# A change to a kernel

A Trainium2 kernel in raw Bass. Each change is traced through the code before it is run; then its result is given, and at the end why.

## The inputs

From the reference program:

~~~python
D_MODEL = 1024
BATCH = 1
SEQ = 256
DEPTH = 1
POOL_WIDTH = 512
POOL_WINDOWS = (2, 4, 8, 16)
POOL_GROUPS = len(POOL_WINDOWS)
POOL_GROUP_WIDTH = POOL_WIDTH // POOL_GROUPS
N_HEADS = 8
HEAD_DIM = 64
ATTN_WIDTH = N_HEADS * HEAD_DIM
N_IDX_HEADS = 4
IDX_DIM = 64
IDX_SCALE = (IDX_DIM ** -0.5) * (N_IDX_HEADS ** -0.5)
ATTN_SCALE = HEAD_DIM ** -0.5
TOPK_MAX = 256
Q_BLOCK = 128
REL_BUCKETS = 32
REL_MAX_DIST = 128
N_BRANCHES = 2
N_EXPERTS = 32
TOP_K_EXPERTS = 4
D_FF = D_MODEL
SWIGLU_LIMIT = 7.0
SWIGLU_ALPHA = 1.702
RMS_EPS = 1e-5
NEG_BIG = -1e30
SPLIT_SIZES = (POOL_WIDTH, ATTN_WIDTH, ATTN_WIDTH, ATTN_WIDTH,
               N_IDX_HEADS * IDX_DIM, IDX_DIM, N_IDX_HEADS, N_BRANCHES * D_MODEL)
D_IN = sum(SPLIT_SIZES)
kernel_name = "hybrid_pool_dsa_gated_moe_block"
_drawn_inputs = setup_inputs
def setup_inputs(seed: int = 0) -> dict:
    key = jax.random.key(seed)
    ks = jax.random.split(key, 20)
    f32 = jnp.float32
    nrm = lambda k, shape, sc: jax.random.normal(k, shape, f32) * sc
    return {
        "x": nrm(ks[0], (BATCH, SEQ, D_MODEL), 1.0),
        "mix_norm": 1.0 + nrm(ks[1], (DEPTH, D_MODEL), 0.02),
        "w_in": nrm(ks[2], (DEPTH, D_MODEL, D_IN), D_MODEL ** -0.5),
        "pool_w": nrm(ks[3], (DEPTH, POOL_GROUPS, POOL_GROUP_WIDTH, POOL_GROUP_WIDTH), POOL_GROUP_WIDTH ** -0.5),
        "pool_scale": 1.0 + nrm(ks[4], (DEPTH, POOL_WIDTH), 0.1),
        "w_branch_pool": nrm(ks[5], (DEPTH, POOL_WIDTH, D_MODEL), POOL_WIDTH ** -0.5),
        "w_branch_attn": nrm(ks[6], (DEPTH, ATTN_WIDTH, D_MODEL), ATTN_WIDTH ** -0.5),
        "rel_bias": nrm(ks[7], (REL_BUCKETS, N_HEADS), 0.5),
        "w_out": nrm(ks[8], (DEPTH, D_MODEL, D_MODEL), D_MODEL ** -0.5),
        "ffn_norm": 1.0 + nrm(ks[9], (DEPTH, D_MODEL), 0.02),
        "w_router": nrm(ks[10], (DEPTH, D_MODEL, N_EXPERTS), D_MODEL ** -0.5),
        "b_router": nrm(ks[11], (DEPTH, N_EXPERTS), 0.01),
        "w1": nrm(ks[12], (DEPTH, N_EXPERTS, D_MODEL, 2 * D_FF), D_MODEL ** -0.5),
        "b1": nrm(ks[13], (DEPTH, N_EXPERTS, 2 * D_FF), 0.01),
        "w2": nrm(ks[14], (DEPTH, N_EXPERTS, D_FF, D_MODEL), D_FF ** -0.5),
        "b2": nrm(ks[15], (DEPTH, N_EXPERTS, D_MODEL), 0.01),
        "final_norm": 1.0 + nrm(ks[16], (D_MODEL,), 0.02),
    }
def setup_inputs(seed=0):
    import zlib
    import numpy as np
    out = dict(_drawn_inputs(seed))
    spreads = {}
    factors = {'b1': 8.0, 'b2': 8.0, 'final_norm': 2.854}
    for name, (base, spread) in spreads.items():
        noise = np.random.default_rng([zlib.crc32(name.encode()), seed]).standard_normal(out[name].shape)
        drawn = base * np.exp(spread * noise) if base else spread * noise
        out[name] = __import__('jax').numpy.asarray(drawn.astype(out[name].dtype))
    for name, factor in factors.items():
        out[name] = (out[name] * factor).astype(out[name].dtype)
    return out
~~~

## The kernel

This version passes the check below. Parts that the changes do not touch are left out, as marked.

~~~python
import concourse.bass as bass
from concourse import mybir
from contextlib import ExitStack
import math
import numpy as np
P = 128
SEQ, D = 256, 1024
TB = SEQ // P
KD = D // P
HALF = 512
POOL_WINDOWS = (2, 4, 8, 16)
NH, DH = 8, 64
# ... lines 13 to 15 left out
NE, TOPE = 32, 4
F = D
# ... lines 18 to 20 left out
SLOTS = 64
ROUNDS = SEQ // SLOTS
# ... lines 23 to 26 left out
SLOT = 2048
FRING = 7
PIECE = SLOT // 2
# ... lines 30 to 33 left out
STEPS = 12
CHUNK = 2 * SLOT
# ... lines 36 to 38 left out
GROUP = 4
PAIRS = NE // 2
TURNS = GROUP * CHUNKS // ERING
K_ID, K_TRI, K_ONE, K_IOTA, K_FOLD, K_BAND = 0, 128, 256, 384, 448, 488
N_CONST = K_BAND + 12 * 128
R_MASK, R_COMB, R_COUNT = 5, 9, 11
def hybrid_block(nc, x, mix_cols, w_in, pool_w, pool_scale, w_bp, w_ba, rel_bias, w_out,
                 ffn_norm, ffn_cols, w_router, b_router, w12, b1, b2, final_norm, consts, bucket_hot, out):
# ... lines 47 to 51 left out
    with ctx:
        def sem(name):
            return ctx.enter_context(nc.semaphore(name))
        base = -(-nc.sbuf_base // 64) * 64
        floats = (nc.sbuf_usable_end - base) // 4
        ctx.enter_context(nc.sbuf_tensor("arena", [P, (nc.sbuf_usable_end - nc.sbuf_base) // 4 - 32], f32))
        top = [0]
        def at(name, off, n, dt=f32, parts=P):
            assert off + n <= floats, (name, off + n, floats)
            return nc.alloc_sbuf_tensor_at(name, [parts, n], dt, offset=base + 4 * off)[:, :]
        def new(name, n, dt=f32):
            off = top[0]
            top[0] = off + -(-n // 8) * 8
            return at(name, off, n, dt)
        hs = new("hs", TB * D).rearrange("p (b d) -> p b d", b=TB)
        cst = new("cst", K_BAND)
# ... lines 68 to 75 stand in the diff
        mcol = new("mcol", KD)
        pscale = new("pscale", 4)
        wiT = new("wiT", SEQ)[DI:DI + NIH, :]
        wi = new("wi", TB * NIH).rearrange("p (b i) -> p b i", b=TB)
        stat = new("stat", 64)
        sq, var, std, rstd = stat[:, 0:4], stat[:, 4:6], stat[:, 6:8], stat[:, 8:10]
        lsum, linv, nlmax, warm = stat[:, 10:12], stat[:, 12:14], stat[:, 14:16], stat[:, 16:18]
        hmax, nhmax, hsum, hinv = (stat[:, 20 + 4 * i:24 + 4 * i].rearrange("p (r b) -> p r b", r=2) for i in range(4))
        m8 = stat[:, 40:48]
        o_xs = top[0]
        xs = new("xs", TB * D).rearrange("p (b d) -> p b d", b=TB)
        o1 = top[0]
        r1 = new("r1", 7680)
        qT = r1[:, 0:1024].rearrange("p (b t) -> p b t", b=4)
        kT = r1[:, 1024:2048].rearrange("p (b t) -> p b t", b=4)
        qiT = r1[:, 2048:2560].rearrange("p (b t) -> p b t", b=2)
        kiT = r1[:, 2560:2816]
        relu = r1[:, 2816:3840].rearrange("p (r j s) -> p r j s", r=2, j=2)
        score = r1[:, 3840:4352].rearrange("p (b s) -> p b s", b=2)
        atth = at("atth", o1 + 2048, 1024, f32r).rearrange("p (g t) -> p g t", g=4)
        attl = at("attl", o1 + 3072, 1024, f32r).rearrange("p (g t) -> p g t", g=4)
        vv = r1[:, 4352:5376].rearrange("p (b c) -> p b c", b=2)
        logit = r1[:, 5376:6144].rearrange("p (r s) -> p r s", r=2)
        prob = r1[:, 6144:6912].rearrange("p (r s) -> p r s", r=2)
# ... lines 100 to 115 stand in the diff
        keepm = new("keepm", TB * SEQ).rearrange("p (b s) -> p b s", b=TB)
        poolw = new("poolw", 4 * P).rearrange("p (g d) -> p g d", g=4)
        o3 = top[0]
        r3 = new("r3", 3584)
        uu = r3[:, 0:1024].rearrange("p (b c) -> p b c", b=2)
        pooledT = r3[:, 1024:2048].rearrange("p (g t) -> p g t", g=4)
        band = r3[:, 2048:3584].rearrange("p (m t) -> p m t", t=P)
        mixh = at("mixh", o3, 1024, f32r).rearrange("p (g t) -> p g t", g=4)
        mixl = at("mixl", o3 + 2048, 1024, f32r).rearrange("p (g t) -> p g t", g=4)
        rt = r3[:, 2048:]
        lg = rt[:, 0:80].rearrange("p (b e) -> p b e", b=2)
        lgt = rt[:, 80:160].rearrange("p (b e) -> p b e", b=2)
        top8 = rt[:, 160:176].rearrange("p (b e) -> p b e", b=2)
        rep8 = rt[:, 176:192].rearrange("p (b e) -> p b e", b=2)
        emask = rt[:, 192:256].rearrange("p (b e) -> p b e", b=2)
        eexp = rt[:, 256:320].rearrange("p (b e) -> p b e", b=2)
        comb = rt[:, 320:386].rearrange("p (b e) -> p b e", b=2)
# ... lines 133 to 138 stand in the diff
        o_bias = top[0]
        bias = new("bias", NH * SEQ).rearrange("p (h s) -> p h s", h=NH)
        o_ring = top[0]
        ring = new("ring", FRING * SLOT).rearrange("p (r n) -> p r n", r=FRING)
        o_gates = top[0]
        gates = new("gates", TB * 2 * D).rearrange("p (i b c) -> p i b c", i=2, b=TB)
        skew = at("skew", o_gates, SEQ)[0:NH, :]
        o_split = top[0]
        wh = new("wh", LOOK * PIECE, f32r).rearrange("p (i n) -> p i n", i=LOOK)
        wl = new("wl", LOOK * PIECE, f32r).rearrange("p (i n) -> p i n", i=LOOK)
        o_hT = top[0]
# ... lines 150 to 155 stand in the diff
        row_dram = nc.dram_tensor("row_dram", (1, NH * SEQ), f32, kind="Internal").ap()
        skew_dram = nc.dram_tensor("skew_dram", (P, NH * SEQ), f32, kind="Internal").ap()
        ring_loaded = [sem(f"ring_loaded{i}") for i in range(FRING)]
        chunk_loaded = [sem(f"chunk_loaded{i}") for i in range(PLACES)]
        chunks_used = sem("chunks_used")
        high_ready, low_ready, piece_used = sem("high_ready"), sem("low_ready"), sem("piece_used")
        x_loaded = [sem(f"x_loaded{b}") for b in range(TB)]
# ... lines 163 to 165 left out
        router_loaded, b1_loaded, b2_loaded = sem("router_loaded"), sem("b1_loaded"), sem("b2_loaded")
# ... lines 167 to 188 left out
        counts_done = sem("counts_done")
        combT_done, combT_ready = sem("combT_done"), sem("combT_ready")
        count_ready = sem("count_ready")
        sel_ready = sem("sel_ready")
        pick_ready, gather_done, xgT_ready = sem("pick_ready"), sem("gather_done"), sem("xgT_ready")
        gpick_ready, gT_done, gT_ready = sem("gpick_ready"), sem("gT_done"), sem("gT_ready")
# ... lines 195 to 201 stand in the diff
        first = [
            (o_masks, END - ERING),
            (o_bias + 3 * CHUNK, END),
            (o_bias, END),
            (o_gates, END),
            (o_bias + CHUNK, END),
# ... lines 208 to 211 left out
            (o_xs, END - ERING),
        ]
        assert len(first) == PLACES and o_masks + SLOT == o3 and o_xs + SLOT == o1 and FRING == 7
        place = [at(f"place{i}", off, CHUNK) for i, (off, _) in enumerate(first)]
# ... lines 216 to 224 left out
        assert len({p[0] for p in slots}) == ERING
        gain_free = 2 * (1 + max(c for c, p in enumerate(plan) if first[p[0]][0] == o_masks))
# ... lines 227 to 234 left out
        def _(sp):
# ... lines 236 to 251 left out
            for w in (w_bp, w_ba, w_out):
                wk = w.rearrange("(k p) n -> p k n", p=P)
                for i in range(wk.shape[1] // 2):
                    load(use, wk[:, 2 * i:2 * i + 2, :], 2, D)
# ... lines 256 to 270 left out
            for c in range(END):
# ... lines 272 to 274 left out
                else:
                    sp.wait_ge(chunks_used, 2 * plan[c][2] + 2)
                chunk(c // CHUNKS, c % CHUNKS, place[plan[c][0]], chunk_loaded[plan[c][0]])
            def load_group(r, g):
                for c in range(GROUP * CHUNKS):
                    i = slots[c % ERING][0]
                    sp.wait_ge(chunks_used, (r * NE + g * GROUP) * STEPS + 2 * (c - ERING + 1))
                    chunk(g * GROUP + c // CHUNKS, c % CHUNKS, place[i], chunk_loaded[i])
            with sp.Fori(1, NE // GROUP) as g:
# ... lines 284 to 286 left out
            with sp.If(most > SLOTS):
                with sp.Fori(1, ROUNDS) as r:
                    with sp.Fori(0, NE // GROUP) as g:
                        load_group(r, g)
            for q in range(4):
                b, half = q // 2, slice(q % 2 * HALF, (q % 2 + 1) * HALF)
                sp.wait_ge(h_ready, 2 * TB + q + 1)
                sp.dma_start(out[b * P:(b + 1) * P, half], hs[:, b, half]).then_inc(out_saved, 16)
            sp.wait_ge(out_saved, 16 * 4)
        @block.gpsimd
        def _(pool):
# ... lines 298 to 304 left out
            pool.dma_start(skew_dram, row_dram.to_broadcast([P, NH * SEQ])).then_inc(skew_saved, 16)
            pool.wait_ge(skew_saved, 16)
            skewed = bass.AP(tensor=skew_dram.tensor, offset=P - 1, ap=[[NH * SEQ - 1, P], [SEQ, NH], [1, SEQ]])
            pool.dma_start(bias, skewed).then_inc(bias_loaded, 16)
            def causal(ready, t, b, fill, done):
                n = P * (b + 1)
                pool.wait_ge(ready, b + 1)
                nc.gpsimd.affine_select(out=t[:, b, 0:n], in_=t[:, b, 0:n], compare_op=ALU.is_ge, fill=fill,
                                        base=P * b, pattern=[[-1, n]], channel_multiplier=1).then_inc(done, 1)
# ... lines 314 to 316 left out
            pool.dma_start(gffn, ffn_norm.partition_broadcast(P)).then_inc(gffn_loaded, 16)
            pool.dma_start(wr, w_router.rearrange("(k p) e -> p k e", p=P)).then_inc(router_loaded, 16)
            pool.dma_start(br, b_router.partition_broadcast(P)).then_inc(router_loaded, 16)
            pool.dma_start(gcol, ffn_cols).then_inc(router_loaded, 16)
            causal(kept_ready, keepm, 1, NEG_BIG, keepm_ready)
            for n, q in enumerate(ORDER):
                half = slice(HALF * (q % 2), HALF * (q % 2 + 1))
                m = hs[:, q // 2, half]
# ... lines 325 to 331 stand in the diff
        @block.scalar
        def _(a):
            a.dma_start(cst, consts[:, 0:K_BAND]).then_inc(cst_loaded, 16)
            a.dma_start(mcol, mix_cols).then_inc(mcol_loaded, 16)
            def squares(i, order):
                for n, q in enumerate(order):
                    b, c = q // 2, q % 2
                    half = slice(c * HALF, (c + 1) * HALF)
# ... lines 340 to 343 left out
                    else:
                        a.wait_ge(scattered, 4 * PAIRS - 3 + n)
                    nc.scalar.activation(hs[:, b, half], YSUM[q][:, :] if i == 2 else xs[:, b, half], ACT.Square,
# ... lines 347 to 349 left out
            def root(i, b):
                a.wait_ge(var_ready, 2 * i + b + 1)
                nc.scalar.activation(std[:, b:b + 1], var[:, b:b + 1], ACT.Sqrt, scale=1.0 / D).then_inc(std_ready, 1)
            def fetch_root_table():
                nc.scalar.activation(warm[:, 0:1], warm[:, 1:2], ACT.Sqrt)
            def high(n):
# ... lines 356 to 359 left out
                nc.scalar.activation(piece_cols(wh[:, n % LOOK, :], n), ring_piece(n), ACT.Copy).then_inc(high_ready, 1)
            def normed_high():
                a.wait_ge(mcol_loaded, 16)
                for k in range(KD):
                    if k % 2 == 0:
                        a.wait_ge(tp_done, k // 2 + 1)
                    ins = nc.scalar.activation(hTh[:, k, :], bank[k // 2][:, (k % 2) * SEQ:(k % 2 + 1) * SEQ], ACT.Copy,
# ... lines 367 to 369 left out
            def merged_high(banks):
                for j in banks:
                    a.wait_ge(tp_done, 4 + j + 1)
                    nc.scalar.activation(hTh[:, 2 * j:2 * j + 2, :],
                                         bank[j][:, :].rearrange("p (k t) -> p k t", k=2), ACT.Copy).then_inc(tp_high, 1)
            def indexer_operands():
                a.wait_ge(piece_used, P_Q)
                for half in (slice(0, DI), slice(DI, 2 * DI)):
                    nc.scalar.activation(kiT[half, :], bank[5][0:DI, 0:SEQ], ACT.Copy).then_inc(idx_ready, 1)
                nc.scalar.activation(wiT, bank[5][DI:DI + NIH, 0:SEQ], ACT.Copy).then_inc(idx_ready, 1)
                nc.scalar.activation(qiT, bank[4][:, :].rearrange("p (b t) -> p b t", b=2), ACT.Copy)\
                    .then_inc(idx_ready, 1)
            def indexer_relu():
                for b in range(TB):
                    n = P * (b + 1)
                    a.wait_ge(sc_done, b + 1)
                    if b == 0:
                        nc.scalar.activation(wi, bank[5][:, 3 * P:3 * P + TB * NIH].rearrange("p (b i) -> p b i", b=TB),
                                             ACT.Copy).then_inc(idx_ready, 1)
# ... lines 389 to 394 left out
            def group_out(g):
                a.wait_ge(piece_used, P_Q + 4 * (g + 1))
                for b in range(2):
                    src = bank[2 * (g % 2) + b][:, :]
                    pair = src.rearrange("p (b t) -> p b t", b=2)
                    if g < 2:
                        nc.scalar.activation((qT if g == 0 else kT)[:, 2 * b:2 * b + 2, :], pair, ACT.Copy)\
                            .then_inc(half_evac, 1)
                    elif g < 4:
                        nc.scalar.activation((vv if g == 2 else uu)[:, b, :], src, ACT.Copy).then_inc(half_evac, 1)
                    else:
                        if g == 4:
                            a.wait_ge(row_saved, 16)
                        nc.scalar.activation(gates[:, (g - 4) // 2, b, HALF * (g % 2):HALF * (g % 2 + 1)], src, ACT.Copy)\
                            .then_inc(half_evac, 1)
            def pooled():
                for i in range(2):
                    a.wait_ge(pool_done, i + 1)
                    nc.scalar.activation(pooledT[:, 2 * i:2 * i + 2, :],
                                         bank[4 + i][:, :].rearrange("p (g t) -> p g t", g=2), ACT.Copy)\
                        .then_inc(pool_evac, 1)
            def mixed_high():
                a.wait_ge(poolw_loaded, 32)
                for g in range(4):
                    a.wait_ge(pool_done, 2 + g // 2 + 1)
                    nc.scalar.activation(mixh[:, g, :], bank[4 + g // 2][:, (g % 2) * SEQ:(g % 2 + 1) * SEQ], ACT.Copy,
                                         scale=pscale[:, g:g + 1]).then_inc(mix_high, 1)
            def exps(h):
# ... lines 423 to 426 left out
                for b, (s0, n) in enumerate(((0, P), (P, SEQ))):
# ... lines 428 to 430 left out
            def probs_transposed(h):
# ... lines 432 to 434 left out
                nc.scalar.activation(pT[:, h % 2, :], bank[4][:, 0:384], ACT.Copy).then_inc(pT_ready, 1)
            def attended_high(pr):
                a.wait_ge(pv_done, 2 * pr + 2)
                nc.scalar.activation(atth[:, pr, :], bank[5][:, 0:SEQ], ACT.Copy).then_inc(att_high, 1)
# ... lines 439 to 441 left out
            for n in range(N_PIECES):
# ... lines 443 to 464 left out
                    if q in (0, 1):
                        probs_transposed(2 * (p - 7) + q)
                    elif q == 2:
                        attended_high(p - 7)
                if n in (39, 41):
                    a.wait_ge(half_evac, 16)
# ... lines 471 to 476 stand in the diff
                a.wait_ge(tp_done, 8 + j + 1)
                nc.scalar.activation(xT[:, 2 * j:2 * j + 2, :],
                                     bank[j][:, :].rearrange("p (k t) -> p k t", k=2), ACT.Copy).then_inc(tp_evac, 1)
            for b in range(TB):
                root(1, b)
            a.wait_ge(parts_done, 1)
            nc.scalar.activation(parts, bank[2][:, 0:SEQ], ACT.Copy).then_inc(parts_ready, 1)
# ... lines 484 to 487 left out
            def copy_xgT(halves, h, buffer):
                a.wait_ge(gather_done, halves)
                nc.scalar.activation(xgT[buffer][:, 4 * h:4 * h + 4, :],
                                     GATHER[:, :].rearrange("p (k s) -> p k s", k=4), ACT.Copy).then_inc(xgT_ready, 1)
            def experts_round(r):
                copy_xgT(r * (2 * PAIRS + 2) + 1, 0, 0)
                if isinstance(r, int):
                    a.wait_ge(combT_done, 1)
                    for half in (slice(0, NE), slice(NE, 2 * NE)):
                        nc.scalar.activation(combT[half, :], bank[3][0:NE, 0:SEQ], ACT.Copy).then_inc(combT_ready, 1)
                copy_xgT(r * (2 * PAIRS + 2) + 2, 1, 0)
                with a.Fori(0, NE // GROUP) as g:
                    for i in range(GROUP):
                        u = r * NE + g * GROUP + i
                        a.wait_ge(gclip_ready, u + 1)
# ... lines 503 to 515 stand in the diff
            with a.If(most > SLOTS):
                with a.Fori(1, ROUNDS) as r:
                    experts_round(r)
                a.wait_ge(scattered, ROUNDS * 4 * PAIRS)
            fetch_root_table()
            squares(2, range(4))
        @block.vector
        def _(v):
            def square_sum(i, b, squares_needed):
                v.wait_ge(squares_ready, 4 * i + squares_needed)
                nc.vector.tensor_scalar(var[:, b:b + 1], sq[:, 2 * b:2 * b + 1], sq[:, 2 * b + 1:2 * b + 2], D * EPS,
# ... lines 527 to 531 left out
            def result(b, c):
                half = slice(c * HALF, (c + 1) * HALF)
                nc.vector.scalar_tensor_tensor(out=hs[:, b, half], in0=YSUM[2 * b + c][:, :], scalar=rstd[:, b:b + 1],
                                               in1=gfin[:, half], op0=ALU.mult, op1=ALU.mult).then_inc(h_ready, 1)
            def low(n):
                v.wait_ge(high_ready, n + 1)
                nc.vector.tensor_tensor(piece_cols(wl[:, n % LOOK, :], n), ring_piece(n),
                                        piece_cols(wh[:, n % LOOK, :], n).bitcast(f32), ALU.subtract)\
                    .then_inc(low_ready, 1)
            def normed_low():
                v.wait_ge(mcol_loaded, 16)
                for k in range(KD):
                    if k % 2 == 0:
                        v.wait_ge(tp_high, k // 2 + 1)
                    ins = nc.vector.scalar_tensor_tensor(out=hTl[:, k, :], in0=bank[k // 2][:, (k % 2) * SEQ:(k % 2 + 1) * SEQ],
                                                         scalar=mcol[:, k:k + 1], in1=hTh[:, k, :].bitcast(f32),
                                                         op0=ALU.mult, op1=ALU.subtract)
                    if k % 2:
                        ins.then_inc(tp_low, 1)
            def merged_low(banks):
                for j in banks:
                    v.wait_ge(tp_high, 4 + j + 1)
                    k = slice(2 * j, 2 * j + 2)
                    nc.vector.tensor_tensor(hTl[:, k, :], bank[j][:, :].rearrange("p (k t) -> p k t", k=2),
                                            hTh[:, k, :].bitcast(f32), ALU.subtract).then_inc(tp_low, 1)
# ... lines 557 to 585 left out
            def mixed_low():
                for g in range(4):
                    v.wait_ge(mix_high, g // 2 * 2 + 2)
                    nc.vector.scalar_tensor_tensor(out=mixl[:, g, :], in0=bank[4 + g // 2][:, (g % 2) * SEQ:(g % 2 + 1) * SEQ],
                                                   scalar=pscale[:, g:g + 1], in1=mixh[:, g, :].bitcast(f32),
                                                   op0=ALU.mult, op1=ALU.subtract).then_inc(mix_low, 1)
            def softmax_in(h):
# ... lines 593 to 606 left out
                for b, (s0, n) in enumerate(((0, P), (P, SEQ))):
# ... lines 608 to 613 left out
            def softmax_out(h):
# ... lines 615 to 618 left out
                for b, (s0, n) in enumerate(((0, P), (P, SEQ))):
# ... lines 620 to 622 left out
            def attended_low(pr):
                v.wait_ge(att_high, pr + 1)
                nc.vector.tensor_tensor(attl[:, pr, :], bank[5][:, 0:SEQ], atth[:, pr, :].bitcast(f32), ALU.subtract)\
                    .then_inc(att_low, 1)
            def gate_quarter(i, n):
                q = ORDER[n] if i else n
                b, half = q // 2, slice(HALF * (q % 2), HALF * (q % 2 + 1))
# ... lines 630 to 634 left out
                g = gates[:, i, b, half]
                nc.vector.tensor_tensor(g if i else hs[:, b, half], bank[4 * i + q][:, :], g, ALU.mult)\
# ... lines 637 to 672 left out
                elif n == 45:
                    merged_low((0, 1))
                    for i in (2, 3):
                        gate_quarter(1, i)
            nc.vector.memset(lg[:, :, NE:], MASKED)
            nc.vector.memset(posn, 0.0)
            nc.vector.memset(comb, 0.0)
# ... lines 680 to 689 stand in the diff
                else:
                    v.wait_ge(piece_used, N_PIECES)
                xh = xs[:, q // 2, HALF * (q % 2):HALF * (q % 2 + 1)]
                nc.vector.tensor_tensor(xh, bank[4 + q][:, :], xh, ALU.add).then_inc(x_ready, 1)
            for j in (0, 1):
                v.wait_ge(tp_done, 8 + j + 1)
                nc.vector.tensor_copy(xT[:, 2 * j:2 * j + 2, :],
# ... lines 697 to 700 left out
            for b in range(TB):
                inverse(1, b)
                nc.vector.scalar_tensor_tensor(out=hs[:, b, :], in0=xs[:, b, :], scalar=rstd[:, b:b + 1],
                                               in1=gffn, op0=ALU.mult, op1=ALU.mult).then_inc(h_ready, 1)
# ... lines 705 to 724 left out
            assert routed[0] == R_MASK
# ... lines 726 to 732 left out
            assert routed[0] == R_COMB
# ... lines 734 to 737 left out
            def make_picks(e):
                for b in range(TB):
                    for i in range(2):
                        ins = nc.vector.tensor_scalar(pick[:, b, i * SLOTS:(i + 1) * SLOTS], iota_r,
                                                      posn[:, b, bass.ds(e + i, 1)], None, ALU.is_equal)
                ins.then_inc(pick_ready, 1)
            def experts_round(r):
                if not isinstance(r, int):
                    v.wait_ge(scattered, r * (4 * PAIRS))
                    nc.vector.tensor_scalar(iota_r, iota_r, float(SLOTS), None, ALU.add).then_inc(iota_ready, 1)
                    v.wait_ge(iota_ready, r + 1)
                make_picks(0)
                if isinstance(r, int):
                    v.wait_ge(counts_done, 1)
                    link(nc.vector.tensor_reduce(cmax, bank[3][0:1, 0:NE], X, ALU.max))
                    assert routed[0] == R_COUNT
                    nc.vector.tensor_copy(count, cmax).then_inc(count_ready, 1)
                with v.Fori(0, NE // GROUP) as g:
                    for i in range(GROUP):
                        e = g * GROUP + i
                        u = r * NE + e
                        if i % 2 == 0:
                            v.wait_ge(gather_done, r * (2 * PAIRS + 2) + e + 2)
                            for b in range(TB):
                                for j in range(2):
                                    ins = nc.vector.tensor_scalar(gpick[:, b, j * SLOTS:(j + 1) * SLOTS], iota_r,
                                                                  posn[:, b, bass.ds(e + j, 1)],
                                                                  comb[:, b, bass.ds(e + j, 1)],
# ... lines 766 to 768 left out
                        v.wait_ge(chunks_used, u * STEPS + KD)
                        nc.vector.tensor_scalar(gclip, GA[:, :], LIMIT, None, ALU.min).then_inc(gclip_ready, 1)
                        nc.vector.tensor_scalar(uclip, UA[:, :], LIMIT, -LIMIT, ALU.min, ALU.max).then_inc(uclip_ready, 1)
                        v.wait_ge(uclip_ready, u + 1)
                        nc.vector.scalar_tensor_tensor(out=uclip, in0=uclip, scalar=1.0, in1=gclip,
                                                       op0=ALU.add, op1=ALU.mult).then_inc(gu_ready, 1)
                        v.wait_ge(sig_ready, u + 1)
# ... lines 776 to 784 stand in the diff
            with v.If(most > SLOTS):
                with v.Fori(1, ROUNDS) as r:
                    experts_round(r)
            v.wait_ge(gfin_loaded, 16)
            square_sum(2, 0, 2)
            inverse(2, 0)
# ... lines 791 to 797 left out
        def _(pe):
            mm = nc.tensor.matmul
# ... lines 800 to 811 left out
            def three(o, ah, al, bh, bl, start, stop, first_in_bank=True):
                mm(o, ah, bh, start=start and first_in_bank, stop=False, skip_group_check=True)
                mm(o, ah, bl, start=False, stop=False, skip_group_check=True)
                return mm(o, al, bh, start=False, stop=stop, skip_group_check=True)
            def piece_idx(n):
                h, l = piece_cols(wh[:, n % LOOK, :], n), piece_cols(wl[:, n % LOOK, :], n)
                for i in range(2):
                    k = 2 * (n - P_IDX) + i
                    for blk, (bk, c0) in enumerate(((bank[4], 0), (bank[4], SEQ), (bank[5], 0))):
                        c = slice(blk * P, (blk + 1) * P)
                        ins = three(bk[:, c0:c0 + SEQ], h[:, i, c], l[:, i, c], hTh[:, k, :], hTl[:, k, :],
                                    k == 0, k == KD - 1, c0 == 0)
                ins.then_inc(piece_used, 1)
            def piece_group(n):
# ... lines 826 to 829 left out
                for i in range(2):
                    k = 2 * kp + i
                    st, sp_ = k == 0, k == KD - 1
                    if g < 2:
                        for blk in range(4):
                            c = slice(blk * P, (blk + 1) * P)
                            ins = three(bank[2 * (g % 2) + blk // 2][:, (blk % 2) * SEQ:(blk % 2 + 1) * SEQ],
                                        h[:, i, c], l[:, i, c], hTh[:, k, :], hTl[:, k, :], st, sp_, blk % 2 == 0)
                    else:
                        for b in range(TB):
                            ins = three(bank[2 * (g % 2) + b][:, :], tok(hTh, k, b), tok(hTl, k, b),
                                        h[:, i, :], l[:, i, :], st, sp_)
                ins.then_inc(piece_used, 1)
            def piece_product(n, n0, nk, ah, al, banks, done, order):
                k = n - n0
                h, l = wh[:, n % LOOK, :], wl[:, n % LOOK, :]
                for i, q in enumerate(order):
# ... lines 847 to 850 left out
                    b, c = q // 2, slice((q % 2) * HALF, (q % 2 + 1) * HALF)
                    ins = three(banks[q][:, :], tok(ah, k, b), tok(al, k, b), h[:, c], l[:, c], k == 0, k == nk - 1)
# ... lines 853 to 855 left out
            def attention_branch():
                for c in range(2):
                    for k in range(4):
# ... lines 859 to 861 left out
                        h, l = wh[:, n % LOOK, c * HALF:(c + 1) * HALF], wl[:, n % LOOK, c * HALF:(c + 1) * HALF]
                        for b in range(TB):
                            ins = three(bank[4 + 2 * b + c][:, :], tok(atth, k, b), tok(attl, k, b), h, l, k == 0, k == 3)
# ... lines 865 to 870 left out
            def indexer_scores():
# ... lines 872 to 875 left out
                for b in range(TB):
                    for i in range(NIH):
                        r, c = DI * (i % 2), SEQ * (i // 2)
                        ins = mm(bank[4 + 2 * b + i % 2][:, c:c + P * (b + 1)], qiT[r:r + DI, i // 2, b * P:(b + 1) * P],
                                 kiT[r:r + DI, 0:P * (b + 1)], start=True, stop=True)
                    ins.then_inc(sc_done, 1)
            def pooling():
# ... lines 883 to 885 left out
                for g in range(4):
                    ug, bk, c = slice(g * P, (g + 1) * P), bank[4 + g // 2], (g % 2) * SEQ
                    mm(bk[:, c:c + P], uu[:, 0, ug], band[:, 3 * g, :], start=True, stop=True)
                    mm(bk[:, c + P:c + SEQ], uu[:, 0, ug], band[:, 3 * g + 1, :], start=True, stop=False)
                    ins = mm(bk[:, c + P:c + SEQ], uu[:, 1, ug], band[:, 3 * g + 2, :], start=False, stop=True)
                    if g % 2:
                        ins.then_inc(pool_done, 1)
            def mixing():
                pe.wait_ge(poolw_loaded, 32)
                for g in range(4):
                    pe.wait_ge(pool_evac, 1 + g // 2)
                    ins = mm(bank[4 + g // 2][:, (g % 2) * SEQ:(g % 2 + 1) * SEQ], poolw[:, g, :], pooledT[:, g, :],
# ... lines 898 to 900 left out
            def logits(p):
# ... lines 902 to 906 left out
                half = (slice(0, DH), slice(DH, 2 * DH))
                for i in range(2):
                    mm(bank[6 + i][:, 0:P], qT[half[i], p, 0:P], kT[half[i], p, 0:P], start=True, stop=True)
                for i in range(2):
                    mm(bank[6 + i][:, P:P + SEQ], qT[half[i], p, P:SEQ], kT[half[i], p, :], start=True, stop=True)\
# ... lines 912 to 921 left out
            def values(p):
                if p >= 1:
                    pe.wait_ge(att_low, p)
                for i in range(2):
                    pe.wait_ge(pT_ready, 2 * p + i + 1)
                    c = slice((2 * p + i) * DH, (2 * p + i + 1) * DH)
                    mm(bank[5][i * DH:(i + 1) * DH, 0:SEQ], vv[:, 0, c], pT[:, i, 0:SEQ], start=True, stop=False)
                for i in range(2):
                    c = slice((2 * p + i) * DH, (2 * p + i + 1) * DH)
                    mm(bank[5][i * DH:(i + 1) * DH, P:SEQ], vv[:, 1, c], pT[:, i, SEQ:SEQ + P], start=False, stop=True)\
# ... lines 932 to 934 left out
            for n in range(N_PIECES):
# ... lines 936 to 962 left out
                if n == 1:
                    pe.wait_ge(table_loaded, 32)
                    mm(bank[6][0:NH, 0:SEQ], table, hot, start=True, stop=True).then_inc(skew_done, 1)
                elif n == 21:
                    pooling()
                elif n == 23:
                    mixing()
                q, p = n % 4, n // 4
                if 24 <= n < 39:
                    if q in (0, 1):
                        transpose_probs(2 * (p - 6) + q)
# ... lines 974 to 983 stand in the diff
            transposes(xs, (0, 1), lambda b, c: (x_ready, 2 * c + b + 1))
            residual(0)
            residual(2)
            pe.wait_ge(wr_ready, 1)
            for k in range(KD):
                if k % 4 == 0:
                    pe.wait_ge(tp_evac, 4)
                o = bank[2][(k % 4) * NE:(k % 4 + 1) * NE, 0:SEQ]
# ... lines 992 to 1004 stand in the diff
            mm(bank[2][:, NE:2 * NE], ones, emask[:, 0, :], start=True, stop=False)
            mm(bank[2][:, NE:2 * NE], tri, emask[:, 1, :], start=False, stop=True).then_inc(rank_done, 1)
            for b in range(TB):
                ins = mm(bank[3][:, 0:NE], ones, emask[:, b, :], start=b == 0, stop=b == 1)
            ins.then_inc(counts_done, 1)
            residual(3)
            def gather(h):
                for k in range(4):
                    d = slice((4 * h + k) * P, (4 * h + k + 1) * P)
                    for b in range(TB):
                        ins = mm(GATHER[:, k * P:(k + 1) * P], hs[:, b, d], pick[:, b, :],
# ... lines 1016 to 1024 left out
            def expert(r, g, i):
                e = g * GROUP + i
                u, u4 = r * NE + e, r * (NE // GROUP) + g
                written_out = isinstance(g, int)
                pair = g * (GROUP // 2) + i // 2
                own = slice((i % 2) * SLOTS, (i % 2 + 1) * SLOTS)
                own_chunk = i * CHUNKS
                for k in range(KD):
                    if i % 2 == 0 and k % 4 == 0:
                        if written_out and i == 0 and k == 4:
                            gather(1)
                        pe.wait_ge(xgT_ready, r * (2 * PAIRS + 2) + 2 * pair + k // 4 + 1)
                    if k % 2 == 0:
                        pair_k = loaded_chunk(u4, own_chunk + k // 2, written_out)
                    w = pair_k[:, (k % 2) * SLOT:(k % 2 + 1) * SLOT]
                    for bk, c in ((GA, 0), (UA, F)):
                        for part, c1 in ((lo, c), (hi, c + HALF)):
                            ins = mm(bk[part, :], xgT[i // 2 % 2][:, k, own], w[:, c1:c1 + HALF],
                                     start=False, stop=k == KD - 1)
                    ins.then_inc(chunks_used, 1)
                if written_out:
# ... lines 1046 to 1048 left out
                    rows = slice((i % 2) * NE, (i % 2 + 1) * NE)
                    mm(YSUM[i][:, :], combT[rows, (i // 2) * P:(i // 2 + 1) * P], b2s[rows, :],
                       start=False, stop=True, skip_group_check=True)
                if i % 2 == 0:
                    pe.wait_ge(gpick_ready, r * PAIRS + pair + 1)
                    for b in range(TB):
                        ins = nc.tensor.transpose(YT[:, b * P:(b + 1) * P], gpick[:, b, :], ident)
                    ins.then_inc(gT_done, 1)
                    pe.wait_ge(pick_ready, r * (PAIRS + 1) + pair + 2)
                else:
                    pe.wait_ge(xgT_ready, r * (2 * PAIRS + 2) + 2 * pair + 3)
                gather(i % 2)
                pe.wait_ge(act_ready, u + 1)
                for c in range(4):
# ... lines 1063 to 1074 stand in the diff
                        rows4 = loaded_chunk(u4, own_chunk + j // 2, written_out).rearrange("p (k n) -> p k n", k=4)
                    w = rows4[:, 2 * (j % 2):2 * (j % 2) + 2, :]
                    for kk in range(2):
                        k = 2 * (j - KD) + kk
                        a_k = actT[:, (k % 4) * P + (k // 4) * SLOTS:(k % 4) * P + (k // 4 + 1) * SLOTS]
# ... lines 1080 to 1093 stand in the diff
            for b in range(TB):
                ins = nc.tensor.transpose(bank[3][0:NE, b * P:(b + 1) * P], comb[:, b, 0:NE], ident)
            ins.then_inc(combT_done, 1)
            for i in range(GROUP):
                expert(0, 0, i)
            with pe.Fori(1, NE // GROUP) as g:
                for i in range(GROUP):
# ... lines 1101 to 1103 left out
            with pe.If(most > SLOTS):
                with pe.Fori(1, ROUNDS) as r:
                    pe.wait_ge(pick_ready, r * (PAIRS + 1) + 1)
                    for h in range(2):
                        pe.wait_ge(xgT_ready, r * (2 * PAIRS + 2) + h)
                        gather(h)
                    with pe.Fori(0, NE // GROUP) as g:
                        for i in range(GROUP):
                            expert(r, g, i)
def constants():
# ... lines 1114 to 1119 left out
    c[:, K_IOTA:K_IOTA + SLOTS] = np.arange(1, SLOTS + 1)
    c[:, K_FOLD:K_FOLD + NE + 1] = s % NE == t[:, 0:NE + 1] % NE
    for g, w in enumerate(POOL_WINDOWS):
# ... lines 1123 to 1126 left out
        for i, m in enumerate(blocks):
            at = K_BAND + (3 * g + i) * P
            c[:, at:at + P] = m
# ... lines 1130 to 1138 left out
def kernel(x, mix_norm, w_in, pool_w, pool_scale, w_branch_pool, w_branch_attn, rel_bias, w_out, ffn_norm,
           w_router, b_router, w1, b1, w2, b2, final_norm):
    import concourse.bacc as bacc
    from concourse.bass_utils import run_bass_kernel_spmd
    arrays = {
        "x": x[0], "mix_cols": mix_norm[0].reshape(KD, P).T, "w_in": w_in[0], "pool_w": pool_w[0],
        "pool_scale": pool_scale[0].reshape(4, P).T, "w_branch_pool": w_branch_pool[0],
        "w_branch_attn": w_branch_attn[0], "rel_bias": rel_bias, "w_out": w_out[0],
        "ffn_norm": ffn_norm[0], "ffn_cols": ffn_norm[0].reshape(KD, P).T,
# ... lines 1148 to 1154 stand in the diff
    arrays = {f"in_{n}": np.ascontiguousarray(a) for n, a in arrays.items()}
    nc = bacc.Bacc("TRN2", target_bir_lowering=False, num_devices=1)
    args = [nc.dram_tensor(n, a.shape, mybir.dt.from_np(a.dtype), kind="ExternalInput").ap() for n, a in arrays.items()]
    out = nc.dram_tensor("out", (SEQ, D), mybir.dt.float32, kind="ExternalOutput").ap()
    hybrid_block(nc, *args, out)
    r = run_bass_kernel_spmd(nc, [arrays], core_ids=[0])
    return r.results[0]["out"].reshape(1, SEQ, D)
~~~

## The check

Each version is built for the chip and then run in the instruction-level simulator with its race detector on. The run must end, and the outputs must be finite and agree with the reference within bounds. A version can fail by a data race, a semaphore race, a deadlock, NaN or inf, wrong values, a read of memory that it has not written, or a refusal by the build. The simulator fills memory that was never written with NaN and refuses most reads of bytes that still belong to an earlier tile. The race detector takes semaphore waits and drains, with what follows from them, as order. Queue order serves between TensorE's matmuls and transposes, except in the row-tile case below; on another engine it does not order a compute instruction's write after an earlier compute instruction's read, whatever the distance. It also counts as data races, when nothing orders them, two engines on one PSUM bank and 32-partition quadrant, reads included; two matmuls from different row tiles of one tiling mode into one bank and quadrant; and two Pool instructions in which different Q7 cores both read or both write the same 16 partitions, the cores being counted from each operand's start partition. A wait on an engine's compute instruction covers its earlier compute instructions. Most reads of SBUF or PSUM bytes last written under another tensor's name are refused, padding included.

## Change 1, to the kernel above

~~~diff
--- before.py
+++ after.py
@@ -68,8 +68,10 @@
         ident, tri = cst[:, K_ID:K_ID + P], cst[:, K_TRI:K_TRI + P]
         ones, iota1 = cst[:, K_ONE:K_ONE + P], cst[:, K_IOTA:K_IOTA + SLOTS]
         fold = cst[:, K_FOLD:K_FOLD + NE + 1]
+        o_gffn = top[0]
         gffn = new("gffn", D)
-        ys = gffn.rearrange("p (c n) -> p c n", c=2)
+        ysh = nc.alloc_sbuf_tensor_at("ysh", [P, D], f32r, offset=base + 4 * o_gffn)[:, :].rearrange("p (c n) -> p c n", c=2)
+        o_wr = top[0]
         wr = new("wr", KD * NE).rearrange("p (k e) -> p k e", k=KD)
         br = new("br", NE)
         gcol = new("gcol", KD)
@@ -100,16 +102,19 @@
         pT = r1[:, 6912:7680].rearrange("p (r s) -> p r s", r=2)
         hot = r1[0:BUCKETS, 6144:6144 + SEQ]
         table = r1[0:BUCKETS, 6400:6400 + NH]
-        b1s = r1[:, 2048:2560]
+        bg = at("bg", o1 + 2048, HALF, f32r)
         b2s = r1[0:2 * NE, 2560:3072]
         xgT = [r1[:, o:o + 1024].rearrange("p (k s) -> p k s", k=KD) for o in (3072, 4352)]
-        gT = r1[:, 4096:4352]
+        gTh = at("gTh", o1 + 4096, SEQ, f32r)
+        gTl = at("gTl", o1 + 7296, SEQ, f32r)
         gclip = r1[:, 5376:5888]
         act = r1[:, 5888:6400]
-        actT = r1[:, 6400:6912]
+        actT = gclip
+        assert o_xs - o_wr >= HALF
+        ysl = [at("ysl0", o1 + 6400, HALF, f32r), at("ysl1", o_wr, HALF, f32r)]
         parts = r1[:, 6400:6656]
         combT = r1[0:2 * NE, 6912:7168]
-        sel = r1[:, 7168:7232]
+        sel = at("sel", o1 + 7552, P, f32r)
         iota_r = r1[:, 7232:7296]
         o_masks = top[0]
         gfin = new("gfin", D)
@@ -133,6 +138,7 @@
         posn = rt[:, 386:454].rearrange("p (b e) -> p b e", b=2)
         cmax = rt[0:1, 454:455]
         uclip = rt[:, 464:976]
+        b1s = rt[:, 464:1488].rearrange("p (i n) -> p i n", i=2)
         pick = rt[:, 976:1232].rearrange("p (b s) -> p b s", b=TB)
         gpick = rt[:, 1232:1488].rearrange("p (b s) -> p b s", b=TB)
         count = at("count", o3 + 2048 + 456, 1, i32, 1)
@@ -150,6 +156,7 @@
         hTh = new("hTh", KD * SEQ, f32r).rearrange("p (k t) -> p k t", k=KD)
         hTl = new("hTl", KD * SEQ, f32r).rearrange("p (k t) -> p k t", k=KD)
         xT = at("xT", o_hT, KD * SEQ).rearrange("p (k t) -> p k t", k=KD)
+        bu = new("bu", HALF, f32r)
         bank = [ctx.enter_context(nc.psum_tensor(f"bank{i}", [P, HALF], f32)) for i in range(8)]
         GA, UA, GATHER, YT = bank[0:4]
         YSUM = bank[4:8]
@@ -195,7 +202,9 @@
         gclip_ready, sig_ready, act_ready = sem("gclip_ready"), sem("sig_ready"), sem("act_ready")
         uclip_ready, gu_ready = sem("uclip_ready"), sem("gu_ready")
         actT_done, actT_ready = sem("actT_done"), sem("actT_ready")
-        y_ready, y1_ready, scattered = sem("y_ready"), sem("y1_ready"), sem("scattered")
+        y_high, y_low, scattered = sem("y_high"), sem("y_low"), sem("scattered")
+        gT_low = sem("gT_low")
+        b1_high, b1_split = sem("b1_high"), sem("b1_split")
         iota_ready = sem("iota_ready")
         out_saved = sem("out_saved")
         END = GROUP * CHUNKS
@@ -325,7 +334,7 @@
                 pool.wait_ge(gated, 4 + n + 1)
                 nc.gpsimd.tensor_tensor(m, m, gates[:, 1, q // 2, half], ALU.add).then_inc(merged, 1)
             pool.wait_ge(piece_used, P_WO)
-            pool.dma_start(b1s, b1).then_inc(b1_loaded, 16)
+            pool.dma_start(b1s, b1.rearrange("i p n -> p i n")).then_inc(b1_loaded, 16)
             pool.dma_start(b2s, b2).then_inc(b2_loaded, 16)
             pool.wait_ge(chunks_used, gain_free)
             pool.dma_start(gfin, final_norm.partition_broadcast(P)).then_inc(gfin_loaded, 16)
@@ -471,6 +480,9 @@
                     for b in range(TB):
                         nc.scalar.activation(gates[:, (n - 39) // 2, b, :], gates[:, (n - 39) // 2, b, :], ACT.Sigmoid)\
                             .then_inc(gate_ready, 1)
+            a.wait_ge(b1_loaded, 16)
+            nc.scalar.activation(bg, b1s[:, 0, :], ACT.Copy).then_inc(b1_high, 1)
+            nc.scalar.activation(bu, b1s[:, 1, :], ACT.Copy).then_inc(b1_high, 1)
             fetch_root_table()
             squares(1, ORDER)
             for j in (2, 3):
@@ -503,13 +515,15 @@
                         nc.scalar.activation(act, gclip, ACT.Sigmoid, scale=ALPHA).then_inc(sig_ready, 1)
                         if i % 2 == 0:
                             a.wait_ge(gT_done, r * PAIRS + g * (GROUP // 2) + i // 2 + 1)
-                            nc.scalar.activation(gT, YT[:, 0:SEQ], ACT.Copy).then_inc(gT_ready, 1)
+                            nc.scalar.activation(gTh, YT[:, 0:SEQ], ACT.Copy).then_inc(gT_ready, 1)
                         copy_xgT(r * (2 * PAIRS + 2) + g * GROUP + i + 3, i % 2, (i // 2 + 1) % 2)
                         a.wait_ge(actT_done, u + 1)
                         nc.scalar.activation(actT, GA[:, :], ACT.Copy).then_inc(actT_ready, 1)
                         a.wait_ge(chunks_used, u * STEPS + STEPS)
                         own = slice((i % 2) * SLOTS, (i % 2 + 1) * SLOTS)
-                        nc.scalar.activation(ys[own, 0, :], YT[0:SLOTS, :], ACT.Copy).then_inc(y_ready, 1)
+                        for c in range(2):
+                            nc.scalar.activation(ysh[own, c, :], YT[c * SLOTS:(c + 1) * SLOTS, :], ACT.Copy)\
+                                .then_inc(y_high, 1)
             experts_round(0)
             a.wait_ge(count_ready, 1)
             most = a.value_load(count[0:1, 0:1], min_val=0, max_val=SEQ)
@@ -680,10 +694,19 @@
             nc.vector.memset(rep8, MASKED)
             nc.vector.tensor_copy(iota_r, iota1).then_inc(iota_ready, 1)
             def make_sel(e):
-                nc.vector.tensor_copy(sel, fold[:, bass.ds(e, 1)].to_broadcast([P, SLOTS])).then_inc(sel_ready, 1)
+                for half in (slice(0, SLOTS), slice(SLOTS, 2 * SLOTS)):
+                    ins = nc.vector.tensor_copy(sel[half, half], fold[half, bass.ds(e, 1)].to_broadcast([SLOTS, SLOTS]))
+                ins.then_inc(sel_ready, 1)
             v.wait_ge(router_loaded, 48)
             nc.vector.tensor_tensor(wr, wr, gcol.unsqueeze(2).to_broadcast([P, KD, NE]), ALU.mult).then_inc(wr_ready, 1)
+            nc.vector.memset(sel[0:SLOTS, SLOTS:2 * SLOTS].bitcast(f32), 0.0)
+            nc.vector.memset(sel[SLOTS:2 * SLOTS, 0:SLOTS].bitcast(f32), 0.0)
             make_sel(0)
+            for i, t in enumerate((bg, bu)):
+                v.wait_ge(b1_high, i + 1)
+                for lo_rows in (slice(NE, 2 * NE), slice(3 * NE, 4 * NE)):
+                    nc.vector.tensor_tensor(t[lo_rows, :], b1s[lo_rows, i, :], t[lo_rows, :].bitcast(f32), ALU.subtract)\
+                        .then_inc(b1_split, 1)
             for n, q in enumerate(ORDER):
                 if n < 3:
                     v.wait_ge(wo_done, n + 1)
@@ -776,9 +799,14 @@
                         v.wait_ge(gu_ready, u + 1)
                         nc.vector.tensor_tensor(act, uclip, act, ALU.mult).then_inc(act_ready, 1)
                         make_sel(e + 1)
-                        v.wait_ge(chunks_used, u * STEPS + STEPS)
+                        if i % 2 == 0:
+                            v.wait_ge(gT_ready, r * PAIRS + g * (GROUP // 2) + i // 2 + 1)
+                            nc.vector.tensor_tensor(gTl, YT[:, 0:SEQ], gTh.bitcast(f32), ALU.subtract).then_inc(gT_low, 1)
                         own = slice((i % 2) * SLOTS, (i % 2 + 1) * SLOTS)
-                        nc.vector.tensor_copy(ys[own, 1, :], YT[SLOTS:2 * SLOTS, :]).then_inc(y1_ready, 1)
+                        for c in range(2):
+                            v.wait_ge(y_high, 2 * u + c + 1)
+                            nc.vector.tensor_tensor(ysl[c][own, :], YT[c * SLOTS:(c + 1) * SLOTS, :],
+                                                    ysh[own, c, :].bitcast(f32), ALU.subtract).then_inc(y_low, 1)
             experts_round(0)
             v.wait_ge(count_ready, 1)
             most = v.value_load(count[0:1, 0:1], min_val=0, max_val=SEQ)
@@ -974,10 +1002,8 @@
                     elif q == 2:
                         values(p - 6)
             lo, hi = slice(0, SLOTS), slice(SLOTS, 2 * SLOTS)
-            def bias1(bk, q0):
-                for q, part in ((q0, lo), (q0 + 1, hi)):
-                    rows = slice(q * NE, (q + 1) * NE)
-                    mm(bk[part, :], sel[rows, :], b1s[rows, :], start=True, stop=False)
+            def bias1(bk, t):
+                mm(bk[:, :], sel, t, start=True, stop=False)
             def residual(q):
                 mm(YSUM[q][:, :], ident, xs[:, q // 2, HALF * (q % 2):HALF * (q % 2 + 1)], start=True, stop=False,
                    skip_group_check=True)
@@ -992,13 +1018,13 @@
                 ins = mm(o, wr[:, k, :], xT[:, k, :], start=k < 4, stop=k >= 4)
             ins.then_inc(parts_done, 1)
             pe.wait_ge(sel_ready, 1)
-            pe.wait_ge(b1_loaded, 16)
-            bias1(GA, 0)
+            pe.wait_ge(b1_split, 4)
+            bias1(GA, bg)
             pe.wait_ge(parts_ready, 1)
             for b in range(TB):
                 ins = mm(bank[3][:, b * NE:(b + 1) * NE], parts[:, b * P:(b + 1) * P], fold[:, 0:NE], start=True, stop=True)
             ins.then_inc(router_done, 1)
-            bias1(UA, 2)
+            bias1(UA, bu)
             residual(1)
             pe.wait_ge(routing, R_MASK)
             mm(bank[2][:, 0:NE], tri, emask[:, 0, :], start=True, stop=True)
@@ -1063,12 +1089,11 @@
                     ins = nc.tensor.transpose(GA[:, c * P:(c + 1) * P], act[:, c * P:(c + 1) * P], ident)
                 ins.then_inc(actT_done, 1)
                 pe.wait_ge(sel_ready, u + 2)
-                bias1(UA, 2)
+                bias1(UA, bu)
                 if i % 2 == 0:
-                    pe.wait_ge(gT_ready, r * PAIRS + pair + 1)
+                    pe.wait_ge(gT_low, r * PAIRS + pair + 1)
                 else:
-                    pe.wait_ge(y_ready, u)
-                    pe.wait_ge(y1_ready, u)
+                    pe.wait_ge(y_low, 2 * u)
                 pe.wait_ge(actT_ready, u + 1)
                 for j in range(KD, STEPS):
                     if j % 2 == 0:
@@ -1080,14 +1105,14 @@
                         for part, c1 in ((lo, 0), (hi, HALF)):
                             ins = mm(YT[part, :], a_k, w[:, kk, c1:c1 + HALF], start=k == 0, stop=k == KD - 1)
                     ins.then_inc(chunks_used, 1)
-                bias1(GA, 0)
+                bias1(GA, bg)
                 if i % 2:
-                    pe.wait_ge(y_ready, u + 1)
-                    pe.wait_ge(y1_ready, u + 1)
+                    pe.wait_ge(y_low, 2 * u + 2)
                     for b in range(TB):
+                        t = slice(b * P, (b + 1) * P)
                         for c in range(2):
-                            mm(YSUM[2 * b + c][:, :], gT[:, b * P:(b + 1) * P], ys[:, c, :],
-                               start=False, stop=True, skip_group_check=True).then_inc(scattered, 1)
+                            three(YSUM[2 * b + c][:, :], gTh[:, t], gTl[:, t], ysh[:, c, :], ysl[c],
+                                  False, True).then_inc(scattered, 1)
             pe.wait_ge(pick_ready, 1)
             gather(0)
             pe.wait_ge(routing, R_COUNT)
@@ -1148,7 +1173,7 @@
         "w_router": w_router[0], "b_router": b_router[0],
         "w12": np.concatenate((w1[0].reshape(NE, 4, 2, P, 2 * F).transpose(0, 1, 3, 2, 4).reshape(NE, 4, P, CHUNK),
                                w2[0].reshape(NE, 2, 4, P, D).transpose(0, 1, 3, 2, 4).reshape(NE, 2, P, CHUNK)), axis=1),
-        "b1": b1[0].reshape(NE, 4, HALF).transpose(1, 0, 2).reshape(4 * NE, HALF),
+        "b1": b1[0].reshape(NE, 4, HALF).transpose(1, 0, 2).repeat(2, axis=0).reshape(2, P, HALF),
         "b2": b2[0].reshape(NE, 2, HALF).transpose(1, 0, 2).reshape(2 * NE, HALF), "final_norm": final_norm,
         "consts": constants(), "bucket_hot": bucket_rows(),
     }
~~~

### Trace

1. Hunks in order.
 - `ysh` (f32r) overlays `gffn`; `o_gffn` and `o_wr` are recorded.
 - In `r1`: `bg` at 2048, `gTh` at 4096, `gTl` at 7296, `sel` [128,128] at 7552, `actT = gclip`, `ysl` at 6400 and at `o_wr`.
 - `b1s` moves to `rt[464:1488]`.
 - `bu` is new, 512 floats after `hTl`.
 - Semaphores `y_high, y_low, gT_low, b1_high, b1_split` replace `y_ready, y1_ready`.
 - Pool's `b1` DMA becomes three-dimensional.
 - Scalar makes `bg`, `bu`, `gTh` and two `ysh` copies.
 - Vector zeroes the off-diagonal of `sel`, splits `bg`/`bu`, and makes `gTl` and `ysl`.
 - TensorE: `bias1` is one 128-row matmul; the scatter uses `three`; waits change.
 - Host: `b1` is repeated and reshaped to (2, 128, 512).

2. Layout of `r1`. `bg` is 2048–2560, `b2s` 2560–3072, `xgT[0]` 3072–4096, `gTh` 4096–4352, `xgT[1]` 4352–5376, `gclip`/`actT` 5376–5888, `act` 5888–6400, `ysl0` 6400–6912, `combT` 6912–7168, `iota_r` 7232–7296, `gTl` 7296–7552, `sel` 7552–7680. These are disjoint and end at 7680. The `o_xs` place covers `xs` and `r1[0:2048]`, since `o_xs + SLOT == o1`, and stops at `bg`. `parts` shares bytes with `ysl0`, but it is read for the router before any expert.

3. `ysl1` at `o_wr`: `wr` 256, `br` 32, `gcol` 8, `mcol` 8, `pscale` 8 give 312, then `wiT` 312–568, `wi` to 576, `stat` to 640. So 512 ends inside `wiT` and `stat` survives; the assert sees 640 ≥ 512. The covered tensors serve the projections and the router, all before expert 0. Vector's first write there waits on `y_high`, far behind `routing`. `gffn` is likewise read for `hs` before the gathers that precede `ysh`.

4. Space. Without `wh`/`wl` the sum of `new` calls, `bu` included, is 44648 floats. `LOOK` is in a left-out line, so the total cannot be formed. With `LOOK = 4` it would be 52840 floats, 211360 bytes, against about 208 KiB (212992 bytes) that the Trainium skill's SBUF page gives as usable. That would fit with 1632 bytes left, before `sbuf_base`. This remains a small risk.

5. Does `b1s` in `rt` meet a live tensor? Its bytes carried `band` and `mixl`, and later carry `uclip` (464–976), `pick` (976–1232) and `gpick` (1232–1488). Pool waits `piece_used, P_WO`, named as the start of the w_out pieces, so the pool branch that reads `mixl` is done. `lg`…`posn`, `cmax` and `count` end below 464.
 Later writes: scalar reads `b1s`, and vector waits `b1_high` 1 and 2. Vector's own reads increment `b1_split`; TensorE waits 4 before the router and `gather(0)` chain. Vector's `pick` depends on the routing, which needs `bank[3]` from TensorE after that wait. The vector wait on `router_done` is in a left-out line, but the router arithmetic cannot go without it. Same-engine write after read is thus ordered through TensorE.

6. Values of the bias. Host order after `repeat(2, axis=0)` is q0,q0,q1,q1 then q2,q2,q3,q3, 32 rows each. `bg` rows 0–31 hold the rounded q0 and rows 32–63 become `b1s - bg`; rows 64–127 do so for q1. `sel[0:64,0:64]` has rows e and e+32 equal to 1, so GA rows 0–63 get high plus low of q0, and rows 64–127 get q1. That matches the old `(q0, lo), (q0 + 1, hi)`. `bu` does q2 and q3. The last `make_sel(32)` uses fold's 33rd column, 32 mod 32 = 0, next round's first expert.

7. `sel` completeness and order. Two memsets fill the off-diagonal blocks and `make_sel(0)` the diagonal; TensorE's `sel_ready, 1` covers the earlier vector writes. Could `make_sel(e+1)` overwrite a `sel` still being read? Vector first waits `chunks_used, u*STEPS+KD`, incremented after the prior expert's `bias1(GA, bg)`, and TensorE completes matmuls in order. `bias1(UA, bu)` of u waits `sel_ready, u+2`: initial 1 plus u+1 calls. Closed by those two waits. The `.bitcast(f32)` memset writes zero, exact in either format; whether the builder wants a rounded f32r producer cannot be read here.

8. Accumulation. `bias1` starts the whole bank on four quadrants, setting its bits; the GA/UA expert matmuls on `lo` and `hi` use `start=False` and add. The Trainium skill's PSUM page has the bits set per quadrant and column, so 128-partition start followed by 64-partition adds gives the right sum. `stop` on each half closes it. The old 32-row row tiles vanish, so no row-tile collision is added.

9. `actT = gclip`. At u: vector reads `gclip` and raises `gu_ready`, waits `sig_ready`, raises `act_ready`; TensorE transposes and raises `actT_done`; scalar then writes. Both readers precede. At u+1 vector rewrites `gclip` after `chunks_used (u+1)*12+8`, behind TensorE's `a_k` reads. Closed.

10. YT within a pair. At u=0, TensorE transposes, raises `gT_done`; scalar writes `gTh`, raises `gT_ready`; vector waits `pair+1`, writes `gTl`, raises `gT_low`; TensorE waits `pair+1` before overwriting YT. Scalar touches YT next only after `chunks_used` 12, itself behind `gT_low`. Next pair's `gTh` write waits the next `gT_done`, after the scatter matmuls.

11. `y_high`/`y_low`. u=0: scalar writes c=0 (1) and c=1 (2); vector waits 1 and 2, raising `y_low` to 2. While scalar reads YT partitions 64–127, vector may read 0–63: different quadrants of one bank, allowed by the PSUM page. u=1: TensorE waits `y_low` 2 before overwriting YT, then 4 before the scatter. u=31: waits 62, then 64. At even u=2, transposes follow the wait for 4. In a later round u is `r*NE+e`, and both counters advance by 64 a round.
 Rewriting `ysh[0:64]` at u=2 waits `chunks_used` 36, after u=1's scatter, which itself waited for vector's reads. `ysl` rewrites wait on that `y_high`.

12. Operand legality. `ysl` subtraction has one PSUM input and one SBUF input, possibly starting in different quadrants; the two-SBUF-input hazard needs both in SBUF. The `bg` subtraction has both inputs at partition 32 or 96. f32r pairs with f32r in `bias1` and in `three`. Each `three` writes 512 columns, one bank, and increments `scattered` once on its last matmul, so still 4 a pair; all 128 rows of `ysh` and `ysl` are written by the odd expert.

13. Does the new vector wait on `b1_high` close a cycle? Scalar reaches the copies after its piece loop; the DMA needs `piece_used P_WO` and `merged`, which come from vector's earlier piece loop. Scalar's `squares(1)` comes after the copies, so it does not hold them. In the expert loop vector has raised `act_ready` and `sel_ready` before waiting `gT_ready`, and `gT_done` precedes both on TensorE. No cycle shows.

14. Weighing: the riskiest access is `b1s` in bytes reused by `uclip`/`pick`; `pe.wait_ge(b1_split, 4)` ahead of the router chain closes it. Remaining doubts are the unseen space total, the f32 memset feeding an f32r matmul, and the group check with a full-bank start. No printed line shows a fault, so a pass is forecast.

Verdict before the run: it passes the check (chance of passing: 75 in 100).

### Result

The version passed the check.

## Why change 1 passed

A near version failed with a data race:

~~~text
RaceCondition: Single-core race (core 0)
WRITE(ysl_80) without proper synchronization with prior op WRITE(place1_88) that updates chunk_loaded1 to 32, but this WRITE only waited on chunk_loaded1 >= 16. The prior op is SDMA packets on HWDGE queue of SP (qSPDynamicHW) engines 0,1,2,3,4,5,6,7,8,9,10,11,12,13,14,15 (#41 on engine 0).
Prior Instruction I-174 :  SP DMACopy wait:S[chunks_used]>=4 out=[dt.float32@place1_88_set:[[4096, 128], [1, 4096]]] in=[dt.float32@in_w12_set+5767168:[[4096, 128], [1, 4096]]] queue=qSPDynamicHW mode=Copy oob_is_err=True cce_op=AluOpType.bypass single_packet=False ant_dge_precooked=True  update:S[chunk_loaded1]+=16
[cut]
~~~

From that version to this one:

~~~diff
--- before.py
+++ after.py
@@ -72,4 +72,5 @@
         gffn = new("gffn", D)
         ysh = nc.alloc_sbuf_tensor_at("ysh", [P, D], f32r, offset=base + 4 * o_gffn)[:, :].rearrange("p (c n) -> p c n", c=2)
+        o_wr = top[0]
         wr = new("wr", KD * NE).rearrange("p (k e) -> p k e", k=KD)
         br = new("br", NE)
@@ -109,5 +110,7 @@
         gclip = r1[:, 5376:5888]
         act = r1[:, 5888:6400]
-        actT = r1[:, 6400:6912]
+        actT = gclip
+        assert o_xs - o_wr >= HALF
+        ysl = [at("ysl0", o1 + 6400, HALF, f32r), at("ysl1", o_wr, HALF, f32r)]
         parts = r1[:, 6400:6656]
         combT = r1[0:2 * NE, 6912:7168]
@@ -147,5 +150,4 @@
         gates = new("gates", TB * 2 * D).rearrange("p (i b c) -> p i b c", i=2, b=TB)
         skew = at("skew", o_gates, SEQ)[0:NH, :]
-        ysl = at("ysl", o_gates - SLOT, D, f32r).rearrange("p (c n) -> p c n", c=2)
         o_split = top[0]
         wh = new("wh", LOOK * PIECE, f32r).rearrange("p (i n) -> p i n", i=LOOK)
@@ -804,5 +806,5 @@
                         for c in range(2):
                             v.wait_ge(y_high, 2 * u + c + 1)
-                            nc.vector.tensor_tensor(ysl[own, c, :], YT[c * SLOTS:(c + 1) * SLOTS, :],
+                            nc.vector.tensor_tensor(ysl[c][own, :], YT[c * SLOTS:(c + 1) * SLOTS, :],
                                                     ysh[own, c, :].bitcast(f32), ALU.subtract).then_inc(y_low, 1)
             experts_round(0)
@@ -1110,5 +1112,5 @@
                         t = slice(b * P, (b + 1) * P)
                         for c in range(2):
-                            three(YSUM[2 * b + c][:, :], gTh[:, t], gTl[:, t], ysh[:, c, :], ysl[:, c, :],
+                            three(YSUM[2 * b + c][:, :], gTh[:, t], gTl[:, t], ysh[:, c, :], ysl[c],
                                   False, True).then_inc(scattered, 1)
             pe.wait_ge(pick_ready, 1)
~~~

The easiest break was the home of `ysl`. Vector rewrites it for every expert while SP keeps loading weight chunks, so it must lie in bytes no chunk place covers.

The near version used `at("ysl", o_gates - SLOT, D, f32r)`. Measured from `o_bias`, `bias` takes 2048 floats and `ring` 14336, so `o_gates` is at 16384 and `ysl` covers 14336–15360. The entry `(o_bias + 3 * CHUNK, END)`, place1, covers 12288–16384. The message shows exactly this pair: SP's DMA into `place1_88` brings `chunk_loaded1` to 32, while the write to `ysl_80` is ordered only after 16. The source offset 5767168 is 11 × 524288, so chunk 11 was landing there.

The line that keeps this version right is `ysl = [at("ysl0", o1 + 6400, HALF, f32r), at("ysl1", o_wr, HALF, f32r)]`. The `o_xs` place ends 2048 floats into `r1`, below 6400, and `o_wr` to `o_wr + 512` ends before `o_xs`, 640 floats on, as `assert o_xs - o_wr >= HALF` demands. No printed place reaches either half. The deciding rule, from the message, is that a write needs proper synchronization with an earlier DMA's write to the same range; here the write had only waited on `chunk_loaded1 >= 16`, short of the 32 to which that DMA brings it.

On a chip. No chip run of this version is shown, and a pass in the simulator leaves that open.

The trace in hindsight. The forecast was right. Steps 2 and 3 decided it: they put `ysl0` past the `o_xs` place and `ysl1` before `xs`. They tested only that one place, not place1 or the rest of the list; four entries are left out.

Step 4's 44648 floats recount, and so do the 52840 floats, 211360 bytes and 1632 bytes left that follow with `LOOK = 4`, which is a guess.

Step 5 is false in "TensorE waits 4 before the router": the `wr` by `xT` matmuls and `parts_done` come first; the wait precedes the `router_done` matmuls. The order still holds.

Step 5 also rested on the unseen value of `P_WO`. Step 13 misplaces two semaphores: TensorE raises `piece_used` and Pool itself raises `merged`, not vector. The pass settles the space, memset and group-check doubts for the checker.

To carry over. When a buffer rewritten during a weight-streaming loop is laid over old bytes, compare its range with every range the streaming DMAs still load in that loop, not only with the tensors it replaces.
